# A change to a kernel

A Trainium2 kernel in raw Bass. Each change is traced through the code before it is run; then its result is given, and at the end why.

## The inputs

From the reference program:

~~~python
D_MODEL = 1024
BATCH = 1
SEQ = 256
DEPTH = 2
N_META = 16
D_CONV = 512
CONV_A_WIDTH = 3
DN_HEADS = 4
DN_HEAD_DIM = 128
DN_DIM = DN_HEADS * DN_HEAD_DIM
DN_CONV_WIDTH = 4
DN_CHUNK = 64
D_MIX = D_CONV + DN_DIM
IN_DIM = 3 * D_CONV + 4 * DN_DIM + 2 * DN_HEADS
SWA_HEADS = 16
SWA_KV_HEADS = 4
SWA_HEAD_DIM = 64
SWA_WINDOW = 128
SWA_BLOCK = 128
D_FF = 2816
FFN_CONV_WIDTH = 3
EPS = 1e-6
N_EVEN = (DEPTH + 1) // 2
N_ODD = DEPTH // 2
N_HEADS = 16
HEAD_DIM = D_MODEL // N_HEADS
D_FF_2 = 4 * D_MODEL
N_MIXERS = 2
N_A_LAYERS = (DEPTH + 1) // 2
N_B_LAYERS = DEPTH // 2
NUM_BUCKETS = 32
MAX_DISTANCE = 128
MOBA_BLOCK = 256
MOBA_TOPK = 3
MOBA_Q_CHUNK = 64
DSA_Q_LORA = 256
DSA_KV_LORA = 256
IDX_HEADS = 8
IDX_DIM = 64
DSA_TOPK_MAX = 256
DSA_Q_CHUNK = 128
DSA_IN_DIM = DSA_Q_LORA + DSA_KV_LORA + IDX_DIM + IDX_HEADS
NEG = -1e30
_drawn_inputs = setup_inputs
def setup_inputs(seed=0):
    out = dict(first_inputs(seed))
    for name, value in second_inputs(seed + 1).items():
        if name != "x":
            out[name + "_2"] = value
    return out
def setup_inputs(seed=0):
    import zlib
    import numpy as np
    out = dict(_drawn_inputs(seed))
    spreads = {}
    factors = {'swa_q_norm_w': 5.555,
     'swa_k_norm_w': 5.458,
     'swa_sinks': 8.0,
     'dsa_g_q_2': 3.002,
     'dsa_g_kv_2': 4.969}
    for name, (base, spread) in spreads.items():
        noise = np.random.default_rng([zlib.crc32(name.encode()), seed]).standard_normal(out[name].shape)
        drawn = base * np.exp(spread * noise) if base else spread * noise
        out[name] = __import__('jax').numpy.asarray(drawn.astype(out[name].dtype))
    for name, factor in factors.items():
        out[name] = (out[name] * factor).astype(out[name].dtype)
    return out
~~~

## The kernel

This version passes the check below. Parts that the changes do not touch are left out, as marked.

~~~python
from contextlib import ExitStack
import numpy as np
import concourse.bass as bass
from concourse import mybir
F32 = mybir.dt.float32
F32R = mybir.dt.float32r
ALU = mybir.AluOpType
ACT = mybir.ActivationFunctionType
AX_X = mybir.AxisListType.X
P = 128
D = 1024
KD = D // P
META = 16
SEQ = 256
T = META + SEQ
DFF = 2816
DFF2 = 4096
GATES = DFF // P
# ... lines 19 to 22 left out
HEADS = 16
# ... lines 24 to 27 left out
LINEARS = (
    ("mix_in", 29, KD, 1, 1), ("mix_out", 8, KD, 1, 1),
    ("up0", 2 * GATES, KD, 1, 1), ("down0", 8, GATES, 2, 1),
    ("swa_in", 12, KD, 1, 1), ("swa_out", 8, KD, 1, 1),
    ("up1", 2 * GATES, KD, 1, 1), ("down1", 8, GATES, 2, 1),
    ("moba_in", 24, KD, 1, 1), ("moba_out", 8, KD, 1, 1),
    ("mlp_up0", DFF2 // P, KD, 1, 1), ("mlp_down0", 8, DFF2 // P, 4, 1),
    ("dsa_in", 6, KD, 1, 1), ("dsa_q", 12, 2, 1, 4), ("dsa_kv", 16, 2, 1, 4),
    ("dsa_out", 8, KD, 1, 1),
    ("mlp_up1", DFF2 // P, KD, 1, 1), ("mlp_down1", 8, DFF2 // P, 4, 1),
# ... lines 38 to 41 left out
SLOT = GATES // 2 * P
PARAMS = (("attn_w", 16), ("ffn_w", 16), ("conv_a", 12), ("dn_conv", 48), ("dn_norm", 1),
          ("q_norm", 1), ("k_norm", 1), ("sinks", 16), ("ffn_conv", 2 * 3 * GATES),
          ("ln_attn", 16), ("ln_mlp", 16), ("g_q", 2), ("g_kv", 2), ("final", 8),
          ("a_log", 1), ("dt_bias", 1), ("rel", HEADS))
VLEN = 3 * P
CONSTS = (("ident", P), ("ones", P), ("levels", 7 * P), ("strict", P), ("incl", P),
          ("head64", 40), ("head128", 15), ("onehot", VLEN), ("swa1", T), ("swa0", META + P),
          ("meta", META), ("causal", 2 * P), ("future", VLEN))
# ... lines 51 to 75 left out
def build(nc, x_t, weights, params_d, consts_d, rel_scratch, out_t):
    ctx = ExitStack()
    with ctx:
        sems = {}
        def S(name):
            if name not in sems:
                sems[name] = ctx.enter_context(nc.semaphore(name))
            return sems[name]
# ... lines 84 to 101 left out
        h = sb("h", [P, KD, T])
        x_hi = sb("x_hi", [P, KD, T], F32R)
        x_lo = sb("x_lo", [P, KD, T], F32R)
        y_hi = sb("y_hi", [P, KD, T], F32R)
        y_lo = sb("y_lo", [P, KD, T], F32R)
# ... lines 107 to 119 left out
        relv = sb("relv", [HEADS, VLEN])
        u_at = top[0]
        u_end = words
        a_hi, at = place(u_at, "a_hi", [P, GATES, T], F32R)
        a_lo, _ = place(at, "a_lo", [P, GATES, T], F32R)
        m_hi, at = place(u_at, "m_hi", [P, DFF2 // P, SEQ], F32R)
        m_lo, _ = place(at, "m_lo", [P, DFF2 // P, SEQ], F32R)
        def U(specs, at):
            out = []
            for name, shape in specs:
                t, at = place(at, name, shape)
                out.append(t)
            assert at <= u_end, (specs[-1][0], at, u_end)
            return out
# ... lines 134 to 138 left out
        def prm_col(name, j=0, n=P):
            a = PARAM_AT[name][0] + j
            return prm[0:n, a:a + 1] if isinstance(a, int) else prm[0:n, bass.ds(a, 1)]
        bank = [ctx.enter_context(nc.psum_tensor(f"bank{i}", [P, 512], F32)) for i in range(8)]
        ident = C("ident")
# ... lines 144 to 150 left out
        y_hi_ready, y_lo_ready = S("y_hi_ready"), S("y_lo_ready")
        a_ready, a_hi_ready, a_lo_ready = S("a_ready"), S("a_hi_ready"), S("a_lo_ready")
        acc_done, ms_done, std_done, rstd_done = (S("acc_done"), S("ms_done"), S("std_done"),
                                                  S("rstd_done"))
        loaded = S("loaded")
        h_loaded = [S(f"h_loaded{i}") for i in range(KD // 2)]
        eps_set = S("eps_set")
        dve_own, act_own, pool_own = S("dve_own"), S("act_own"), S("pool_own")
        out_done = S("out_done")
        NORMS = {"mix_in": 0, "up0": 1, "swa_in": 2, "up1": 3, "moba_in": 4, "mlp_up0": 5,
                 "dsa_in": 6, "mlp_up1": 7, "final": 8}
        Y0 = {"mix_out": 0, "swa_out": 8, "moba_out": 16, "dsa_q": 24, "dsa_out": 28}
        A0 = {"down0": 0, "down1": GATES, "mlp_down0": 2 * GATES,
              "mlp_down1": 2 * GATES + DFF2 // P}
        PAIR0 = {"up0": 0, "up1": GATES}
        ACT0 = {"up0": 0, "up1": GATES, "mlp_up0": 2 * GATES, "mlp_up1": 2 * GATES + DFF2 // P}
# ... lines 167 to 169 left out
        RESID = {"mix_out": "up0", "down0": "swa_in", "swa_out": "up1", "down1": "moba_in",
# ... lines 171 to 176 left out
        def cols(name, t=0):
            if name == "swa_out" or (name == "up1" and t % 2 == 0):
                return META - LAG, SEQ + LAG
            return (META, SEQ) if name in SECOND or name in ("up1", "down1") else (0, T)
# ... lines 181 to 194 left out
        fin, = U([("fin", [P, KD, SEQ])], u_at)
# ... lines 196 to 246 left out
        def norm_sum(pe, name):
            k = NORMS[name]
            a, n = (META, SEQ) if name in SECOND or name == "final" else (0, T)
# ... lines 250 to 252 left out
        def pe_linear(pe, name, tiles=None):
# ... lines 254 to 264 left out
            begun, chunk = {"swa_out": (2, SWA_EARLY), "moba_out": (3, MOBA_EARLY)}.get(name, (0, 0))
            for t in range(begun):
                pe_tile(pe, lin, t, ready=ready if t == 0 else None, part=(chunk, KD))
            for t in range(begun, min(4, tiles)):
# ... lines 269 to 272 left out
                if name == "mix_in" and t == 3:
                    pe.wait_ge(loaded, 16)
                    nc.tensor.matmul(bank[7][0:HEADS, 0:VLEN],
# ... lines 276 to 289 left out
        def act_std(act, name):
            k = NORMS[name]
            n = SEQ if name in SECOND or name == "final" else T
            act.wait_ge(ms_done, k + 1)
            nc.scalar.activation(std[:, 0:n], bank[4][:, 0:n], ACT.Sqrt, bias=eps[:, 0:1],
                                 scale=1.0 / D).then_inc(std_done, 1)
        def dve_rstd(dve, name):
            k = NORMS[name]
            n = SEQ if name in SECOND or name == "final" else T
            dve.wait_ge(std_done, k + 1)
            nc.vector.reciprocal(rstd[:, 0:n], std[:, 0:n]).then_inc(rstd_done, 1)
# ... lines 301 to 317 left out
        def pool_squares(pool, c):
# ... lines 319 to 323 left out
            if c == KD - 1:
# ... lines 325 to 372 left out
        def gated_slots(eng, name, slot_a, slot_b):
# ... lines 374 to 376 left out
            with eng.Fori(0, (GATES - 4) // 2) as i:
# ... lines 378 to 380 left out
            for j in (GATES - 2, GATES - 1):
                slot_a(j, 0)
                slot_b(j, 0)
        def conv_w(name, tap, j):
            return prm_col("ffn_conv", (0 if name == "up0" else 3 * GATES) + tap * GATES + j)
        def dve_gated(dve, name):
# ... lines 387 to 427 left out
            product(GATES - 1, 0)
            low(GATES - 1, 0)
        def act_gated(act, name):
# ... lines 431 to 456 left out
            silu(GATES - 1, 0)
            high(GATES - 1, 0)
        (qkv, zs, expb, decb, betab, a_t, qk_t, dm, bt, bv, braw, ba, g1, g2, g3, l2s, l2r, colsb,
# ... lines 460 to 467 stand in the diff
        sqb, _ = place(squares_at, "sqb", [P, 8, T])
        kd, _ = place(squares_at + 2 * 3 * 512, "kd", [P, 3, 512])
        oT = place(where[y_hi.name] + 4 * T, "oT", [P, 4, T])[0]
        pb, _ = place(u_at + 12 * T + 3 * 4 * T, "pb", [P, 2, 512])
        state, _ = place(squares_at + 3 * 3 * 512, "state", [P, 2, 4, P])
        xm, _ = place(u_at + 8 * T, "xm", [P, 2, 512])
        xt, _ = place(u_at + 12 * T + 2 * 4 * T, "xt", [P, 2, 512])
# ... lines 475 to 495 left out
        BC = (bank[0], bank[1], bank[2], bank[7])
# ... lines 497 to 516 left out
        def dve_mix(dve, name):
            lin = LIN[name]
            def conv(t, i, *between):
# ... lines 520 to 522 left out
                for (tap, done), other in zip(taps, between):
                    nc.vector.scalar_tensor_tensor(
                        out=cb[:, t % 2, :], in0=g[:, tap:tap + T], scalar=dn_w(tap, t + 4 * i),
                        in1=cb[:, t % 2, :], op0=ALU.mult, op1=ALU.add).then_inc(done, 1)
                    other()
                    if tap:
                        dve.wait_ge(done, t + 1 + 4 * i)
# ... lines 530 to 542 left out
            def plain(t, dst, n=P):
                wait_tile(dve, lin, t)
                nc.vector.tensor_tensor(dst, tile_bank(lin, t)[0:n, 0:T], rstd[0:n, :],
                                        ALU.mult).then_inc(evac_done, 1)
            def side(k):
# ... lines 548 to 556 left out
                if part == 1 and j:
                    y_low(dve, "mix_out", j - 1, av[:, (j - 1) % 2, :])
# ... lines 559 to 569 left out
                if k == SIDES - 1:
                    y_low(dve, "mix_out", 3, av[:, 1, :])
            mix_slots(dve, slot)
            dve.wait_ge(S("rel_done"), 1)
            nc.vector.tensor_tensor(relv[:], bank[7][0:HEADS, 0:VLEN], C("future", HEADS),
                                    ALU.add).then_inc(S("rel_ready"), 1)
            dve_rest(dve, lin.piece0 + BA + AHEAD)
            conv(QKV - 1, 0, nothing, lambda: plain(BA, braw[:, :], 36), nothing)
# ... lines 578 to 580 left out
            dve_link(dve, nc.vector.tensor_scalar(g3[0:4, :], braw[0:4, :], prm_col("dt_bias", 0, 4), 0.0,
                                                  ALU.add, ALU.max))
# ... lines 583 to 589 stand in the diff
                                             ALU.add).then_inc(S("rows_ready"), 1)
            dve_link(dve, nc.vector.tensor_scalar(g1[32:36, :], g1[32:36, :], 1.0, None, ALU.add))
            nc.vector.reciprocal(ba[32:36, :], g1[32:36, :]).then_inc(S("rows_ready"), 1)
# ... lines 593 to 596 left out
                "p (n k) -> p n k", n=2)).then_inc(S("cols_ready"), 1)
            for hd in range(4):
# ... lines 599 to 605 stand in the diff
                if f == 0:
                    dve.wait_ge(S("mix_silu"), QKV)
                nc.vector.scalar_tensor_tensor(
                    out=qkv[:, f, :], in0=qkv[:, f, :], scalar=P ** -0.5 if f < 4 else 1.0,
                    in1=BC[f % 4][:, 0:T], op0=ALU.mult, op1=ALU.mult).then_inc(S("bc_read"), 1)
# ... lines 611 to 625 left out
            for n, (t0, c) in enumerate(CH):
# ... lines 627 to 633 left out
                nc.vector.tensor_tensor(a3, a3, C("strict", c)[:, 0:c].unsqueeze(1).to_broadcast([c, 4, c]),
# ... lines 635 to 639 left out
                nc.vector.tensor_tensor(q3, q3, C("incl", c)[:, 0:c].unsqueeze(1).to_broadcast([c, 4, c]),
                                        ALU.mult).then_inc(S("qk_t_ready"), 1)
            side(7)
            for level, n in INVERSE:
# ... lines 644 to 647 left out
                if level == 1:
                    dve.wait_ge(bt_ready[n], 1)
                    nc.vector.tensor_tensor(by_head(xt_of(n)[0:c, 0:w]),
                                            ident[0:c, 0:c].unsqueeze(1).to_broadcast([c, 4, c]),
                                            by_head(bt[0:c, n, 0:w]), ALU.subtract).then_inc(xt_ready[n], 1)
# ... lines 653 to 665 left out
            for n, (t0, c) in enumerate(CH):
                if n:
                    dve.wait_ge(S("ks_done"), n)
                    for hd in range(4):
                        hs = slice(hd * P, (hd + 1) * P)
                        ins = nc.vector.scalar_tensor_tensor(
                            out=rr[0:c, hs], in0=bank[0][0:c, hs], scalar=negc[0:c, n, hd:hd + 1],
                            in1=bv[0:c, n, hs], op0=ALU.mult, op1=ALU.add)
# ... lines 674 to 694 left out
            nc.vector.reciprocal(l2r[0:4, :], l2s[0:4, :]).then_inc(S("on_ready"), 1)
            side(15)
            dve.wait_ge(S("oz_ready"), 4)
            for hd in range(4):
                dve.wait_ge(S("on_bc"), hd + 1)
                nc.vector.tensor_tensor(zs[:, hd, :], zs[:, hd, :], bank[4 + hd][:, 0:T],
                                        ALU.mult).then_inc(S("y_ready"), 1)
            for hd in range(4):
                y_low(dve, "mix_out", 4 + hd, zs[:, hd, :])
# ... lines 704 to 707 left out
        def act_mix(act, name):
# ... lines 709 to 727 left out
            def side(k):
# ... lines 729 to 734 left out
                elif part == 0 and j:
                    y_high(act, "mix_out", j - 1, av[:, (j - 1) % 2, :], j)
# ... lines 737 to 740 left out
                if k == SIDES - 1:
                    y_high(act, "mix_out", 3, av[:, 1, :], 4)
# ... lines 743 to 750 left out
            act_link(act, nc.scalar.activation(g1[0:4, :], braw[0:4, :], ACT.Abs,
                                               bias=prm_col("dt_bias", 0, 4)))
            act_link(act, nc.scalar.activation(g1[0:4, :], g1[0:4, :], ACT.Exp, scale=-1.0))
            nc.scalar.activation(g1[32:36, :], braw[32:36, :], ACT.Exp, scale=-1.0)
            nc.scalar.activation(small[0:4, 0:1], prm_col("a_log", 0, 4), ACT.Exp)
            nc.scalar.activation(g2[0:4, :], g1[0:4, :], ACT.Ln, bias=1.0).then_inc(S("gates_act"), 1)
# ... lines 757 to 759 left out
            nc.scalar.activation(l2s[:], bank[5][0:8, 0:T], ACT.Sqrt, bias=eps[0:8, 0:1],
                                 scale=1.0).then_inc(S("l2_std"), 1)
            side(4)
            for hd in range(4):
                act.wait_ge(S("bc_done"), hd + 1)
                nc.scalar.activation(decb[:, hd, :], BC[hd][:, 0:T], ACT.Copy).then_inc(
                    S("decb_ready"), 1)
                nc.scalar.activation(expb[:, hd, :], BC[hd][:, 0:T], ACT.Exp).then_inc(
# ... lines 768 to 780 left out
            for i, (x, n) in enumerate(ROWS):
# ... lines 782 to 786 left out
                for hd in range(4):
                    hs = slice(hd * P, (hd + 1) * P)
                    ins = nc.scalar.activation(
                        (bv if x == 8 else kd)[0:c, n, hs], bank[4 - 4 * (i % 2)][0:c, hs], ACT.Copy,
                        scale=colsb[0:c, n, 32 + hd:33 + hd] if x == 8 else kdc[0:c, n, hd:hd + 1])
                ins.then_inc(S("rows_read"), 1)
            for level, n in INVERSE:
# ... lines 794 to 796 left out
                dst = xm_of(n)[0:c, 0:w] if level == 1 else p_of(n)[0:c, 0:w]
                nc.scalar.activation(dst, INV_BANKS[n][0][0:c, 0:w], ACT.Copy).then_inc(p_ready[n], 1)
# ... lines 799 to 809 left out
            nc.scalar.activation(l2s[0:4, :], bank[5][0:4, 0:T], ACT.Sqrt, bias=eps[0:4, 0:1],
                                 scale=1.0 / P).then_inc(S("on_std"), 1)
            side(15)
            for hd in range(4):
                y_high(act, "mix_out", 4 + hd, zs[:, hd, :], 5 + hd)
# ... lines 815 to 817 left out
            act.wait_ge(S("y_ready"), count)
            nc.scalar.activation(y_hi[:, c, a:a + n], y, ACT.Copy).then_inc(y_hi_ready, 1)
# ... lines 820 to 825 stand in the diff
                                        ALU.mult).then_inc(S("sqk_ready"), 1)
            def glu(j):
# ... lines 828 to 834 left out
            for level, n in INVERSE:
# ... lines 836 to 844 left out
                nc.gpsimd.tensor_tensor(by_head(bt[0:c, n, 0:w]), by_head(a_t[0:c, n, 0:w]),
                                        m.unsqueeze(1).to_broadcast([c, 4, c]),
# ... lines 847 to 852 left out
        def pe_mix(pe, name):
# ... lines 854 to 868 left out
            for n, (t0, c) in enumerate(CH):
                tr = nc.tensor.transpose(bank[6][0:c, n * 36:(n + 1) * 36], ba[0:36, t0:t0 + c],
                                         ident[0:36, 0:36])
            tr.then_inc(S("cols_ps"), 1)
            for b in range(16):
# ... lines 874 to 876 left out
                    pe.wait_ge(S("expb_ready"), b - 4 + 1)
                if b >= 8:
# ... lines 879 to 888 stand in the diff
            for n, (t0, c) in enumerate(CH):
                for x, bk in ((4, bank[n]), (0, bank[5 + n])):
# ... lines 891 to 897 left out
            for i, (x, n) in enumerate(ROWS):
# ... lines 899 to 901 left out
                for hd in range(4):
                    tr = nc.tensor.transpose(bank[4 - 4 * (i % 2)][0:c, hd * P:(hd + 1) * P],
                                             qkv[:, x + hd, t0:t0 + c], ident)
# ... lines 905 to 908 left out
            for level in range(1, 8):
                for n in (1, 2, 0):
# ... lines 911 to 914 left out
                    if level == 1:
                        pe.wait_ge(xt_ready[n], 1)
                        for hd in range(4):
                            hs = slice(hd * c, (hd + 1) * c)
                            mm = nc.tensor.transpose(pbank[0:c, hs], xt_of(n)[0:c, hs], ident[0:c, 0:c])
                    else:
# ... lines 921 to 925 left out
                        for hd in range(4):
                            hs = slice(hd * c, (hd + 1) * c)
                            mm = nc.tensor.matmul(pbank[0:c, hs], bt[0:c, n, hs], xm_of(n)[0:c, hs],
# ... lines 929 to 946 left out
            for n, (t0, c) in enumerate(CH):
# ... lines 948 to 955 left out
                for hd in range(4):
                    hs = slice(hd * P, (hd + 1) * P)
                    mm = nc.tensor.matmul(bank[1][0:c, hs], xt_of(n)[0:c, hd * c:(hd + 1) * c],
                                          rr[0:c, hs] if n else bv[0:c, n, hs], start=True, stop=True)
# ... lines 960 to 987 left out
            mm.then_inc(S("on_sum"), 1)
# ... lines 989 to 996 stand in the diff
            rounds = lin.tiles // 4 - 1
# ... lines 998 to 1003 left out
        def dve_store(dve, name, dst):
            lin = LIN[name]
            n = cols(name)[1]
            def slot(t, i):
# ... lines 1008 to 1011 left out
                nc.vector.tensor_tensor(dst[:, t + 4 * i, :], tile_bank(lin, t)[:, 0:n],
# ... lines 1013 to 1048 left out
        def att_pe(pe, at, before=None, tile=None, rows=None):
            s = at.s
            nb, no = len(at.score_banks), len(at.out_banks)
            def turn(u):
# ... lines 1053 to 1057 left out
                for b, dst, keys, c0 in at.turns:
                    tr = nc.tensor.transpose(bank[b][0:keys, dst:dst + P],
                                             at.sm[:, u % 3, c0:c0 + keys], ident)
                tr.then_inc(s["turned"], 1)
            def values(u):
# ... lines 1063 to 1069 left out
                if rows is not None:
# ... lines 1071 to 1098 left out
            for step in range(HEADS + 3):
# ... lines 1100 to 1106 left out
                if rows is not None and step % 2 == 1:
                    values(step - 3)
                    if step < HEADS:
                        rows(step // 2)
# ... lines 1111 to 1120 left out
        def att_dve(dve, at, extra=None, tile=None, after=None):
            s = at.s
            for step in range(HEADS + 5):
# ... lines 1124 to 1141 left out
                if 0 <= u < HEADS:
# ... lines 1143 to 1147 left out
                    nc.vector.reciprocal(at.st[:, u, 8:10], den).then_inc(s["rec"], 1)
# ... lines 1149 to 1160 left out
        def o_cols(at):
            return (0, T) if at.sink else (META, SEQ)
# ... lines 1163 to 1168 left out
        def att_act(act, at, tile=None, rows=None, after=None):
            s = at.s
            a, n = o_cols(at)
            for step in range(HEADS + 4 + (1 if at.sides else 0)):
# ... lines 1173 to 1188 left out
                if rows is not None and u % 2 == 1 and u < HEADS:
                    rows(u // 2)
# ... lines 1191 to 1267 left out
        def pair_reduce(dve, at, p):
            for j in range(2):
# ... lines 1270 to 1272 left out
                if at.extra:
                    nc.vector.tensor_copy(at.slot(u)[:, at.wa:at.c0 + at.wb + 1:at.wb + 1],
                                          prm_col("sinks", u).to_broadcast([P, 2]))
# ... lines 1276 to 1285 left out
        def pair_norm(dve, at, p):
            for j in range(2):
                u = 2 * p + j
                at.wait(dve, "exp", 2 * u + 2)
                nc.vector.reciprocal(at.st[:, u, 6:8], at.st[:, u, 4:6]).then_inc(at.s["rec"], 1)
                at.wait(dve, "rec", u + 1)
                if at.first:
                    nc.vector.tensor_tensor(
                        smx[:, p % 2, :, HD * j:HD * j + META],
                        at.slot(u)[:, 0:2 * at.c0].rearrange("p (x c) -> p x c", x=2)[:, :, 0:META],
                        at.st[:, u, 6:8].unsqueeze(2).to_broadcast([P, 2, META]), ALU.mult)
# ... lines 1297 to 1301 left out
        def pair_low(dve, at, p):
            dve.wait_ge(y_hi_ready, Y0[at.y] + p + 1)
            nc.vector.tensor_tensor(y_lo[:, p, META:T], OUT_BANK[:, 0:SEQ],
# ... lines 1305 to 1318 left out
        def pair_high(act, at, p):
            at.wait(act, "o", p + 1)
            nc.scalar.activation(y_hi[:, p, META:T], OUT_BANK[:, 0:SEQ], ACT.Copy).then_inc(y_hi_ready, 1)
# ... lines 1322 to 1324 left out
        (qs, sqr, vrow, sm_s, pt_s, ptx, st_s, ks4, kr4, smm, ptm, mst, vmbd, kbd, msv, rqv, msm, rqm,
         halves, sel4, smx) = U([
# ... lines 1327 to 1330 left out
            ("msm", [META, HEADS]), ("rqm", [META, HEADS]), ("halves", [P, HEADS]), ("sel4", [4, 2 * P]), ("smx", [P, 2, 2, P])], u_at)
        swa = Pairs(
            "swa", "swa_out", T, W0, META, 1,
# ... lines 1334 to 1346 left out
        def dve_swa(dve, name):
# ... lines 1348 to 1357 left out
            nc.vector.tensor_copy(sel4[:].rearrange("p (a b) -> p a b", b=HD),
                                  ident[0:4, 0:4].unsqueeze(2).to_broadcast([4, 4, HD]))
# ... lines 1360 to 1364 left out
            nc.vector.reciprocal(kr4[:], ks4[:]).then_inc(S("swa_dve"), 1)
# ... lines 1366 to 1381 left out
            def meta_scores():
                dve.wait_ge(S("meta_pe"), 1)
                dve.wait_ge(S("rq_ready"), HEADS)
                dve_link(dve, nc.vector.tensor_tensor(
                    heads, META_IN[0:META, 0:256].rearrange("p (u k) -> p u k", k=META),
                    rqm[:].unsqueeze(2).to_broadcast([META, HEADS, META]), ALU.mult))
                dve_link(dve, nc.vector.tensor_tensor(
                    heads, heads, C("meta", META).unsqueeze(1).to_broadcast([META, HEADS, META]), ALU.add))
# ... lines 1390 to 1393 left out
                nc.vector.tensor_tensor(heads, heads, mst[:, 0, :].unsqueeze(2).to_broadcast([META, HEADS, META]),
                                        ALU.subtract).then_inc(S("meta_dve"), 1)
            def meta_norm():
# ... lines 1397 to 1399 left out
                dve_link(dve, nc.vector.reciprocal(mst[:, 3, :], mst[:, 2, :]))
                nc.vector.tensor_tensor(heads, heads, mst[:, 3, :].unsqueeze(2).to_broadcast([META, HEADS, META]),
# ... lines 1402 to 1424 left out
        def act_swa(act, name):
# ... lines 1426 to 1451 left out
            for p in range(SWA_STEPS):
# ... lines 1453 to 1457 left out
                if p < HEADS // 2:
                    if p < 6:
                        act_round(act, lin.piece0 + 6 + p + AHEAD)
# ... lines 1461 to 1466 stand in the diff
                    nc.scalar.activation(heads_of(smm), heads_of(smm), ACT.Exp).then_inc(S("meta_act"), 1)
# ... lines 1468 to 1505 left out
        def pe_swa(pe, name):
# ... lines 1507 to 1520 left out
            def extra_turn(p):
# ... lines 1522 to 1524 left out
                for dst, x in ((0, 1), (P, 0)):
                    tr = nc.tensor.transpose(bank[7][:, 2 * P + dst:2 * P + dst + P], smx[:, p % 2, x, :], ident)
# ... lines 1527 to 1544 left out
            for c in range(2):
                for f in range(2):
                    tr = nc.tensor.transpose(bank[6][:, 256 * c + P * f:256 * c + P * (f + 1)],
                                             qs[:, 10 + f, META + P * c:META + P * (c + 1)], ident)
            tr.then_inc(S("swa_pe"), 1)
            pe.wait_ge(S("swa_act"), 1)
            for f in range(2):
                for j in range(2):
                    mm = nc.tensor.matmul(bank[5][HD * j:HD * j + META, P * f + HD * j:P * f + HD * (j + 1)],
                                          qs[:, 10 + f, 0:META], ident[:, HD * j:HD * (j + 1)],
# ... lines 1555 to 1559 left out
            out = LIN["swa_out"]
            def early(c):
                pe.wait_ge(y_lo_ready, Y0["swa_out"] + c + 1)
            for p in range(SWA_STEPS):
# ... lines 1564 to 1585 left out
                if p == 7:
                    pe.wait_ge(S("meta_dve"), 3)
                    for t in range(HEADS // 2):
                        tr = nc.tensor.transpose(META_OUT[:, META * t:META * (t + 1)],
                                                 smm[:, t, :, :].rearrange("p j c -> p (j c)"),
                                                 ident[0:META, 0:META])
# ... lines 1592 to 1594 left out
                        mm = nc.tensor.matmul(META_OUT[:, P + 4 * META * f:P + 4 * META * (f + 1)], vmbd[:, f, :],
                                              ptm[:, 4 * META * f:4 * META * (f + 1)], start=True, stop=True)
# ... lines 1597 to 1605 stand in the diff
            "moba", "moba_out", 2 * P, P, 0, 0,
            lambda p, r, g: qm[r, p, P * g:P * (g + 1)],
            lambda p, r, g: qm[r, 8 + p, 0:P * (g + 1)],
# ... lines 1609 to 1617 stand in the diff
                for j in range(4):
                    f = 4 * (b % 2) + j
                    tr = nc.tensor.transpose(bank[4 + b][:, j * P:(j + 1) * P],
                                             src[:, first + f, P * (b // 2):P * (b // 2 + 1)], ident)
                tr.then_inc(S(sem), 1)
        def act_value_rows(act, dst, sem, ready):
            for b in range(4):
                act.wait_ge(S(sem), b + 1)
                nc.scalar.activation(dst[:, b // 2, 512 * (b % 2):512 * (b % 2 + 1)], bank[4 + b][:],
                                     ACT.Copy).then_inc(S(ready), 1)
        def dve_moba(dve, name):
            lin = LIN[name]
            def tile(t):
                wait_tile(dve, lin, t)
                dst, n = qm[:, 8 * (t % 3) + t // 3, :], SEQ
                if t % 3 == 0:
                    nc.vector.scalar_tensor_tensor(out=dst, in0=tile_bank(lin, t)[:, 0:n],
                                                   scalar=HD ** -0.5, in1=rstd[:, 0:n], op0=ALU.mult,
                                                   op1=ALU.mult).then_inc(evac_done, 1)
                else:
                    nc.vector.tensor_tensor(dst, tile_bank(lin, t)[:, 0:n], rstd[:, 0:n],
# ... lines 1639 to 1645 left out
            dve.wait_ge(S("bias_loaded"), 16)
            for p in range(HEADS // 2):
# ... lines 1648 to 1655 left out
                if more:
                    rest(t)
                    tile(t + 1)
                    rest(t + 1)
                    rest(t + 2)
# ... lines 1661 to 1668 stand in the diff
            round_(0)
            act_std(act, name)
            round_(1)
            round_(2)
            for p in range(HEADS // 2):
# ... lines 1674 to 1678 left out
                nc.scalar.activation(vrow_m[:, :, p * P:(p + 1) * P],
                                     bank[7][:, 0:SEQ].rearrange("p (c k) -> p c k", c=2),
# ... lines 1681 to 1689 left out
        def pe_moba(pe, name):
            lin = LIN[name]
            out = LIN["moba_out"]
            def value_turn(p):
# ... lines 1694 to 1696 left out
                for c in range(2):
                    tr = nc.tensor.transpose(bank[7][:, c * P:(c + 1) * P],
                                             qm[:, 16 + p, c * P:(c + 1) * P], ident)
# ... lines 1700 to 1730 left out
        def dve_mlp(dve, name):
            lin = LIN[name]
            def low(t, i):
                dve.wait_ge(a_hi_ready, ACT0[name] + t + 1 + 4 * i)
                nc.vector.tensor_tensor(m_lo[:, t + 4 * i, :], av[:, t % 2, 0:SEQ],
                                        m_hi[:, t + 4 * i, :].bitcast(F32),
                                        ALU.subtract).then_inc(a_lo_ready, 1)
            def slot(t, i):
# ... lines 1739 to 1742 left out
                nc.vector.scalar_tensor_tensor(out=vr[:, t % 2, 0:SEQ], in0=tile_bank(lin, t)[:, 0:SEQ],
                                               scalar=0.0, in1=rstd[:, 0:SEQ], op0=ALU.max,
# ... lines 1745 to 1749 left out
        def act_mlp(act, name):
# ... lines 1751 to 1757 left out
            def squares(t, i):
                act.wait_ge(evac_done, lin.tile0 + t + 1 + 4 * i)
                nc.scalar.activation(av[:, t % 2, 0:SEQ], vr[:, t % 2, 0:SEQ],
                                     ACT.Square).then_inc(S("mlp_sq"), 1)
                nc.scalar.activation(m_hi[:, t + 4 * i, :], vr[:, t % 2, 0:SEQ],
# ... lines 1763 to 1765 left out
        (ds_, qq, kv, vrow_d, bias_d, sm_d, pt_d, st_d, b2) = U([
            ("ds_", [P, 6, SEQ]), ("qq", [P, 12, SEQ]), ("kv", [P, 16, SEQ]), ("vrow_d", [P, 2, D]),
            ("bias_d", [P, HEADS, 2 * P]), ("sm_d", [P, 3, 3 * P]), ("pt_d", [P, 2, 3 * P]),
            ("st_d", [P, HEADS, 10]), ("b2", [P, 2, 3 * P])], u_at)
        sqd, _ = place(u_at + 18 * SEQ, "sqd", [P, 4, SEQ])
        hs2, after = place(u_at + 18 * SEQ + 4 * SEQ, "hs2", [2, SEQ])
        hr2, _ = place(after, "hr2", [2, SEQ])
        rl, _ = place(u_at + 34 * SEQ + 2 * D + HEADS * 2 * P, "rl", [P, 2, 3 * P])
# ... lines 1774 to 1784 left out
        def dve_dsa(dve, name):
# ... lines 1786 to 1788 left out
            nc.vector.reciprocal(hr2[:], hs2[:]).then_inc(S("c_rec"), 1)
            dve.wait_ge(evac_done, lin.tile0 + 6)
            for f in range(4):
                dve.wait_ge(S("c_bc"), f // 2 + 1)
                nc.vector.scalar_tensor_tensor(
                    out=ds_[:, f, :], in0=ds_[:, f, :], scalar=prm_col("g_q" if f < 2 else "g_kv", f % 2),
                    in1=bank[5 + f // 2][:, 0:SEQ], op0=ALU.mult, op1=ALU.mult).then_inc(S("c_ready"), 1)
# ... lines 1796 to 1800 left out
            for t in range(12):
# ... lines 1802 to 1804 left out
                nc.vector.tensor_scalar(qq[:, t, :], tile_bank(q, t)[:, 0:SEQ],
# ... lines 1806 to 1839 left out
            def bias_ready(dve, u):
                dve.wait_ge(S("b2_ready"), 2 * u + 2)
# ... lines 1842 to 1849 stand in the diff
            for f in range(4):
                act.wait_ge(S("c_ready"), f + 1)
                nc.scalar.activation(y_hi[:, f, META:T], ds_[:, f, :], ACT.Copy).then_inc(y_hi_ready, 1)
# ... lines 1853 to 1858 stand in the diff
                    act.wait_ge(S("score_done"), 2 * hd - 2)
                nc.scalar.activation(rl[:, hd % 2, :], bank[4 + hd % 4][:, 0:3 * P],
# ... lines 1861 to 1863 left out
            for t in range(16):
# ... lines 1865 to 1867 left out
                nc.scalar.activation(kv[:, t, :], tile_bank(kvl, t)[:, 0:SEQ], ACT.Copy).then_inc(evac_done, 1)
            act_value_rows(act, vrow_d, "dv_turned", "dv_ready")
            att_act(act, dsa)
        def pool_dsa(pool, name):
            lin = LIN[name]
            for f in range(4):
                pool.wait_ge(evac_done, lin.tile0 + f + 1)
# ... lines 1875 to 1882 stand in the diff
                                        ALU.add).then_inc(S("b2_ready"), 1)
                nc.gpsimd.tensor_tensor(b2[:, u % 2, 2 * P:3 * P], bias_d[:, u, P:2 * P],
                                        pick[:, 2 * P:3 * P], ALU.add).then_inc(S("b2_ready"), 1)
        def pe_dsa(pe, name):
            pe_linear(pe, name, 5)
            for f in range(4):
                pe.wait_ge(S("sqd_ready"), f + 1)
                g = f // 2
                mm = nc.tensor.matmul(bank[4][0:2, 0:SEQ], C("head128")[:, 7 - g:9 - g], sqd[:, f, :],
# ... lines 1892 to 1895 left out
            for g in range(2):
                nc.tensor.matmul(bank[5 + g][:, 0:SEQ], ident[0:2, g:g + 1].to_broadcast([2, P]), hr2[:],
                                 start=True, stop=True).then_inc(S("c_bc"), 1)
            pe.wait_ge(evac_done, LIN[name].tile0 + 6)
            for g in range(2):
                tr = nc.tensor.transpose(bank[4][:, 8 * g:8 * (g + 1)], ds_[0:8, 5, P * g:P * (g + 1)],
                                         ident[0:8, 0:8])
# ... lines 1903 to 1922 left out
        def dve_final(dve):
            dve_rstd(dve, "final")
            for c in range(KD):
                nc.vector.scalar_tensor_tensor(out=fin[:, c, :], in0=h[:, c, META:T],
                                               scalar=prm_col("final", c), in1=rstd[:, 0:SEQ],
# ... lines 1928 to 1949 left out
        def _(sp):
            def load(lin, g, i=0):
                slot, turn = at_piece(g, i, RING)
                if g >= RING:
                    sp.wait_ge(lo_ready, g - RING + 1 + i * RING)
# ... lines 1955 to 1961 stand in the diff
                lin = LIN[name]
                g = lin.piece0
                if lin is LIN["mix_in"]:
                    load(lin, g)
                    for c in range(0, KD, 2):
                        sp.dma_start(h[:, c:c + 2, :], x_t[c:c + 2].rearrange("c p t -> p c t")
                                     ).then_inc(h_loaded[c // 2], 16)
                    load(lin, g + 1)
                    load(lin, g + 2)
                    sp.dma_start(cst[:, 0:2 * P], consts_d[:, 0:2 * P]).then_inc(S("ones_loaded"), 16)
                    load(lin, g + 3)
# ... lines 1973 to 1983 left out
            for c in range(KD):
                sp.wait_ge(S("final_ready"), c + 1)
                sp.dma_start(out_t[c], fin[:, c, :]).then_inc(out_done, 16)
            sp.wait_ge(out_done, 16 * KD)
        @block.scalar
        def _(act):
            act.dma_start(prm[:], params_d).then_inc(S("prm_loaded"), 16)
            act_round(act, 0)
            act.wait_ge(S("prm_loaded"), 16)
            for c in range(KD):
                act.wait_ge(h_loaded[c // 2], 16)
                act_x_hi(act, "mix_in", c)
            for g in range(1, AHEAD):
                act_round(act, g)
            for c in range(KD):
                nc.scalar.activation(sqb[:, c, :], h[:, c, :], ACT.Square).then_inc(S("x_squared"), 1)
# ... lines 2000 to 2003 left out
        def _(dve):
            nc.vector.memset(eps[:], EPS).then_inc(eps_set, 1)
            nc.vector.memset(gb[:], 0.0).then_inc(eps_set, 1)
            dve_rest(dve, 0)
            dve.wait_ge(S("prm_loaded"), 16)
            for c in range(KD):
                dve.wait_ge(h_loaded[c // 2], 16)
                dve_x_lo(dve, "mix_in", c)
            for g in range(1, AHEAD):
                dve_rest(dve, g)
            dve.wait_ge(S("x_squared"), KD)
# ... lines 2015 to 2036 left out
def constants():
# ... lines 2038 to 2042 left out
    put("ident", (i == j).astype(np.float32))
# ... lines 2044 to 2054 left out
    dist = 2 * P - 1 - np.arange(VLEN)
    hot = (rel_bucket(np.maximum(dist, 0))[None, :] == np.arange(BUCKETS)[:, None]) & (dist >= 0)[None, :]
    put("onehot", hot.astype(np.float32))
    put("future", np.broadcast_to(np.where(dist < 0, NEG, 0.0)[None, :], (HEADS, VLEN)))
# ... lines 2059 to 2079 left out
def lay_out(a):
# ... lines 2081 to 2084 left out
    rates = np.zeros((D, P), np.float32)
# ... lines 2086 to 2091 left out
    mats = {"mix_in": np.concatenate(parts, 1), "mix_out": a["mix_w_out"][0]}
    for n in range(2):
        up = a["ffn_w_up"][n].reshape(D, 2, GATES, P).transpose(0, 2, 1, 3)
        mats[f"up{n}"] = up.reshape(D, 2 * DFF)
# ... lines 2096 to 2098 left out
    wq = a["swa_wq"][0].reshape(D, HEADS, HD)[:, SWA_ORDER].reshape(D, D)
    wk, wv = a["swa_wk"][0], a["swa_wv"][0]
    mats["swa_in"] = np.concatenate([wk, wq[:, :P], wv, wq[:, P:]], 1)
    mats["swa_out"] = a["swa_wo"][0].reshape(HEADS, HD, D)[SWA_ORDER].reshape(D, D)
    qkv_w = a["moba_w_qkv_2"][0].reshape(D, 3, KD, P).transpose(0, 2, 1, 3)
    mats["moba_in"] = qkv_w.reshape(D, 3 * D)
    mats["moba_out"] = a["moba_w_o_2"][0]
    w = a["dsa_w_in_2"][0]
    heads_w = np.zeros((D, P), np.float32)
# ... lines 2108 to 2110 left out
    uk = a["dsa_w_uk_2"][0].transpose(2, 0, 1).reshape(2 * P, D)
    uv = a["dsa_w_uv_2"][0].transpose(1, 0, 2).reshape(2 * P, D)
# ... lines 2113 to 2137 left out
    x_t = np.ascontiguousarray(h0.T).reshape(KD, P, T)
    return x_t, weights, prm
def kernel(**inputs):
# ... lines 2141 to 2148 left out
    rel = nc.dram_tensor("rel_scratch", (HEADS, P, VLEN), F32, kind="Internal").ap()
    out = nc.dram_tensor("out", (KD, P, SEQ), F32, kind="ExternalOutput").ap()
    build(nc, ap["x_t"], {k: ap[f"w_{k}"] for k in weights}, ap["prm"], ap["cst"], rel, out)
    r = run_bass_kernel_spmd(nc, [arrays], core_ids=[0])
    return r.results[0]["out"].reshape(D, SEQ).T[None]
~~~

## The check

Each version is built for the chip and then run in the instruction-level simulator with its race detector on. The run must end, and the outputs must be finite and agree with the reference within bounds. A version can fail by a data race, a semaphore race, a deadlock, NaN or inf, wrong values, a read of memory that it has not written, or a refusal by the build. The simulator fills memory that was never written with NaN and refuses most reads of bytes that still belong to an earlier tile.

## Change 1, to the kernel above

~~~diff
--- before.py
+++ after.py
@@ -460,8 +460,8 @@
          ecol, negc, dlast, kdc, glast) = U([
             ("qkv", [P, 12, T]), ("zs", [P, 4, T]), ("expb", [P, 4, T]), ("decb", [P, 4, T]),
             ("betab", [P, 4, T]), ("a_t", [P, 3, 512]), ("qk_t", [P, 3, 512]), ("dm", [P, 3, 512]),
-            ("bt", [P, 3, 512]), ("bv", [P, 3, 512]), ("braw", [36, T]), ("ba", [36, T]),
-            ("g1", [36, T]), ("g2", [36, T]), ("g3", [36, T]), ("l2s", [8, T]), ("l2r", [8, T]),
+            ("bt", [P, 3, 512]), ("bv", [P, 3, 512]), ("braw", [36, T]), ("ba", [P, T]),
+            ("g1", [36, T]), ("g2", [36, T]), ("g3", [36, T]), ("l2s", [8, T]), ("l2r", [P, T]),
             ("colsb", [P, 3, 36]), ("ecol", [P, 3, 4]), ("negc", [P, 3, 4]), ("dlast", [P, 3, 4]),
             ("kdc", [P, 3, 4]), ("glast", [P, 3, 4])], u_at)
         squares_at = u_at + 12 * T + 4 * 4 * T
@@ -583,7 +583,7 @@
             dve_link(dve, nc.vector.tensor_tensor(g3[0:4, :], g3[0:4, :], g2[0:4, :], ALU.add))
             dve_link(dve, nc.vector.tensor_scalar(g3[0:4, :], g3[0:4, :], small[0:4, 0:1], -1.0,
                                                   ALU.mult, ALU.mult))
-            dve.wait_ge(S("cleared"), 2)
+            dve.wait_ge(S("cleared"), 3)
             for t0, c in CH:
                 nc.vector.tensor_tensor_scan(ba[0:4, t0:t0 + c], C("ones", 4)[:, 0:1].to_broadcast([4, c]),
                                              g3[0:4, t0:t0 + c], 0.0, ALU.mult,
@@ -599,7 +599,7 @@
                 dve.wait_ge(S("bc_done"), 4 + hd + 1)
                 nc.vector.tensor_copy(betab[:, hd, :], BC[hd][:, 0:T]).then_inc(S("bc_read"), 1)
             dve.wait_ge(S("l2_std"), 1)
-            nc.vector.reciprocal(l2r[:], l2s[:]).then_inc(S("l2_ready"), 1)
+            nc.vector.reciprocal(l2r[0:8, :], l2s[:]).then_inc(S("l2_ready"), 1)
             side(5)
             for f in range(8):
                 dve.wait_ge(S("bc_done"), 8 + f + 1)
@@ -820,6 +820,7 @@
         def pool_mix(pool, name):
             nc.gpsimd.memset(ba[:], 0.0).then_inc(S("cleared"), 1)
             nc.gpsimd.memset(colsb[:], 0.0).then_inc(S("cleared"), 1)
+            nc.gpsimd.memset(l2r[:], 0.0).then_inc(S("cleared"), 1)
             for f in range(8):
                 pool.wait_ge(S("mix_silu"), f + 1)
                 nc.gpsimd.tensor_tensor(sqb[:, f, :], qkv[:, f, :], qkv[:, f, :],
@@ -879,10 +880,9 @@
                     pe.wait_ge(S("bc_read"), b - 8 + 1)
                     if b == 8:
                         pe.wait_ge(S("l2_ready"), 1)
-                rows = 36 if b < 8 else 8
                 col = (b, 32 + b - 4, b - 8)[min(b // 4, 2)]
-                nc.tensor.matmul(BC[b % 4][:, 0:T], ident[0:rows, col:col + 1].to_broadcast([rows, P]),
-                                 (ba if b < 8 else l2r)[0:rows, :], start=True,
+                nc.tensor.matmul(BC[b % 4][:, 0:T], ident[:, col:col + 1].to_broadcast([P, P]),
+                                 (ba if b < 8 else l2r)[:], start=True,
                                  stop=True).then_inc(S("bc_done"), 1)
             side(6)
             pe.wait_ge(S("bc_read"), 12)
@@ -989,8 +989,8 @@
             side(15)
             pe.wait_ge(S("on_ready"), 1)
             for hd in range(4):
-                nc.tensor.matmul(bank[4 + hd][:, 0:T], ident[0:4, hd:hd + 1].to_broadcast([4, P]),
-                                 l2r[0:4, :], start=True, stop=True).then_inc(S("on_bc"), 1)
+                nc.tensor.matmul(bank[4 + hd][:, 0:T], ident[:, hd:hd + 1].to_broadcast([P, P]),
+                                 l2r[:], start=True, stop=True).then_inc(S("on_bc"), 1)
         def store_rounds(eng, lin, slot):
             for t in range(4):
                 slot(t, 0)
@@ -1461,6 +1461,9 @@
                     pair_exps(act, swa, p)
                     if p + 1 < HEADS // 2:
                         squares_mean(p + 1)
+                    else:
+                        act.wait_ge(S("rel_stored"), 16)
+                        load_bias(act, bias_m, 0, HEADS)
                 if p == 7:
                     act.wait_ge(S("meta_dve"), 2)
                     nc.scalar.activation(mst[:, 1, :], mst[:, 1, :], ACT.Exp).then_inc(S("meta_act"), 1)
@@ -1597,9 +1600,10 @@
                     mm.then_inc(S("meta_pe"), 1)
             pe.wait_ge(swa.s["max"], swa.before["max"] + 2 * HEADS)
             pe_tile(pe, out, 1, part=(0, SWA_EARLY))
-        qm, vrow_m, bias_m, sm_m, pt_m, st_m = U([
-            ("qm", [P, 24, SEQ]), ("vrow_m", [P, 2, D]), ("bias_m", [P, HEADS, 2 * P]),
-            ("sm_m", [P, 4, 3 * P]), ("pt_m", [P, 2, 2, 3 * P]), ("st_m", [P, HEADS, 8])], u_at)
+        qm, vrow_m, sm_m, pt_m, st_m = U([
+            ("qm", [P, 24, SEQ]), ("vrow_m", [P, 2, D]), ("sm_m", [P, 4, 3 * P]),
+            ("pt_m", [P, 2, 2, 3 * P]), ("st_m", [P, HEADS, 8])], u_at)
+        bias_m, = U([("bias_m", [P, HEADS, 2 * P])], u_at + 2 * GATES * T)
         CAUSAL_TURNS = ((4, 0, P, 2 * P), (4, P, P, 0), (4, 2 * P, P, P))
         MOBA_EARLY = 7
         moba = Pairs(
@@ -1609,9 +1613,9 @@
             lambda p, j, chunk: vrow_m[:, chunk, (2 * p + j) * HD:(2 * p + j + 1) * HD],
             lambda u: bias_m[:, u, :], lambda u: bias_m[:, u, P:2 * P], lambda u, x: 1.0,
             (sm_m, pt_m, st_m))
-        def load_bias(act, dst):
-            act.dma_start(dst[:], bass.AP(rel_scratch.tensor, P - 1,
-                                          [[VLEN - 1, P], [P * VLEN, HEADS], [1, 2 * P]])
+        def load_bias(act, dst, u0, n):
+            act.dma_start(dst[:, u0:u0 + n, :], bass.AP(rel_scratch.tensor, P - 1 + u0 * P * VLEN,
+                                                        [[VLEN - 1, P], [P * VLEN, n], [1, 2 * P]])
                           ).then_inc(S("bias_loaded"), 16)
         def value_rows(pe, src, first, sem):
             for b in range(4):
@@ -1661,8 +1665,6 @@
                     tile(t + 2)
             pair_low(dve, moba, HEADS // 2 - 1)
         def act_moba(act, name):
-            act.wait_ge(S("rel_stored"), 16)
-            load_bias(act, bias_m)
             lin = LIN[name]
             def round_(t):
                 act_round(act, lin.piece0 + t + AHEAD)
@@ -1842,8 +1844,8 @@
             att_dve(dve, dsa, extra=bias_ready)
         def act_dsa(act, name):
             lin = LIN[name]
-            load_bias(act, bias_d)
             act_store(act, name)
+            load_bias(act, bias_d, 0, HEADS // 4)
             act.wait_ge(S("c_sum"), 1)
             nc.scalar.activation(hs2[:], bank[4][0:2, 0:SEQ], ACT.Sqrt, bias=eps[0:2, 0:1],
                                  scale=1.0 / (2 * P)).then_inc(S("c_std"), 1)
@@ -1853,6 +1855,7 @@
             q = LIN["dsa_q"]
             for j in range(q.pieces):
                 act_round(act, q.piece0 + j + AHEAD)
+                load_bias(act, bias_d, (j + 1) * HEADS // 4, HEADS // 4)
             for hd in range(8):
                 act.wait_ge(S("idx_done"), hd + 1)
                 if hd >= 2:
@@ -1875,8 +1878,8 @@
                 nc.gpsimd.tensor_tensor(sqd[:, f, :], ds_[:, f, :], ds_[:, f, :],
                                         ALU.mult).then_inc(S("sqd_ready"), 1)
             pool.wait_ge(S("pick_ready"), 1)
-            pool.wait_ge(S("bias_loaded"), 32)
             for u in range(HEADS):
+                pool.wait_ge(S("bias_loaded"), 32 + 16 * (u // (HEADS // 4)))
                 if u >= 2:
                     dsa.wait(pool, "max", 2 * (u - 2) + 2)
                 nc.gpsimd.tensor_tensor(b2[:, u % 2, 0:2 * P], bias_d[:, u, :], pick[:, 0:2 * P],
@@ -1955,7 +1958,7 @@
                 sp.dma_start(raw[:, slot, 0:lin.width],
                              weights[lin.name][g - lin.piece0 + i * RING]).then_inc(landed[slot], 16)
             for name in ORDER:
-                if name == "mix_out":
+                if name == "swa_out":
                     sp.wait_ge(S("rel_ready"), 1)
                     sp.dma_start(rel_scratch, relv[:].unsqueeze(1).to_broadcast([HEADS, P, VLEN])
                                  ).then_inc(S("rel_stored"), 16)
~~~

### Trace

1. The hunks, in order.
   - `ba` goes from `[36, T]` to `[P, T]` and `l2r` from `[8, T]` to `[P, T]`.
   - The DVE wait on `cleared` goes from 2 to 3.
   - The first reciprocal writes `l2r[0:8, :]`.
   - Pool adds a third memset, of `l2r`, with a third `cleared` increment.
   - The 16 broadcast matmuls into `BC` contract over 128 rows of `ba` or `l2r`. The four `on_bc` matmuls into banks 4 to 7 do the same.
   - `act_swa`, step p = 7, waits `rel_stored` and loads all of `bias_m`.
   - `bias_m` moves to `u_at + 2 * GATES * T`.
   - `load_bias` takes `u0, n`; the load at the head of `act_moba` is removed.
   - `act_dsa` loads `bias_d` in four quarters, all on `bias_loaded`.
   - Pool waits `32 + 16 * (u // 4)` per head.
   - SP stores `rel_scratch` before `swa_out` instead of before `mix_out`.

2. Do all 128 rows of `ba` and `l2r` hold numbers? Pool's `memset(ba[:], 0.0)` and `memset(l2r[:], 0.0)` now cover every row. DVE passes `cleared >= 3` before the scan writes `ba[0:4]`, and later writes `ba[32:36]` and `l2r[0:8]`. Only three increments of `cleared` are printed, and the wait asks for all of them. PE waits `l2_ready` before b = 8, which DVE raises after that wait. The matmuls of `ba` depend on DVE's scan and reciprocal, signalled through `rows_ready`. This closes.

3. Are the values the same? For b = 0, `ident[:, 0]` picks row 0; for b = 5, col = 32 + 1 = 33; for b = 15, col = 7. The remaining rows are zero times zero. In the `on_bc` loop, rows 4 to 7 of `l2r` hold the old finite reciprocals and rows 8 to 127 hold zero; `ident[:, hd]` has zeros there. Operands are fp32 from SBUF partition 0, the output is 272 columns, below 512. This closes.

4. Do the taller tiles hit an alias? Words per partition are unchanged. In the mix layout `a_t` begins at 28T = 7616, the five 1536-word tiles end at 15296, `braw` is 15296 to 15568, `ba` 15568 to 15840, and `l2r` follows `g1`, `g2`, `g3`, `l2s` at 16928 to 17200. `sqb` covers 7616 to 9792, `kd` ends at 12224 and `state` at 13248. None reaches `ba` or `l2r`.

5. Does the new place of `bias_m` fit? `2 * 22 * 272` = 11968 words, plus 16 * 256 = 4096, ends at 16064. `m_lo` already ends at 16384 and the DSA tiles at 17696. The other MoBA tiles take 6144 + 2048 + 1536 + 1536 + 128 = 11392 words, below 11968. `a_hi` and `a_lo` of `up1` and `down1` end exactly at 11968. No overlap appears with either.

6. Can the load at p = 7 overwrite a live SWA tile? The SWA list is placed at `u_at` and its first shapes are left out, so its total cannot be formed. `smx`, the last printed one, is 512 words. The printed lines neither show an overlap nor exclude one; this stays open, and no finding rests on it.

7. Can `act.wait_ge(S("rel_stored"), 16)` deadlock? For p = 0 to 5 Activation calls `act_round(act, lin.piece0 + 6 + p + AHEAD)`, reaching `piece0 + 11 + AHEAD`. `swa_in` has 12 pieces, so with a positive `AHEAD` the last such rounds belong to `swa_out`, whose loads SP issues after the moved store. SP itself waits `rel_ready`, raised in `dve_mix` long before. No cycle appears. `relv` is its own `sb` tile outside the U area, so the later read sees the same bytes.

8. Does MoBA still see its bias? `dve.wait_ge(S("bias_loaded"), 16)` stays in `dve_moba`, and the load at p = 7 is the first increment. Only one DMA on the semaphore is in flight then, because the DSA loads are issued in `act_dsa`. This closes.

9. Are the new DMA patterns right? The DRAM offset is `P - 1 + u0 * P * VLEN` with head step `P * VLEN`. For u0 = 4 that begins at head 4, and the destination `dst[:, 4:8, :]` matches. `dsa_q` has 12 tiles with a last field of 4. If that groups four tiles a piece, there are 3 pieces, so u0 is 4, 8, 12 and all 16 heads are filled. The total is 16 + 4 * 16 = 80, and the last Pool wait is 32 + 16 * 3 = 80. Counts agree.

10. Is the destination `bias_d` free? It lies at 10752 to 14848, over `m_lo`. The first quarter is now issued after `act_store`, later than before, and `dsa_in` follows the residual of `mlp_down0`. `sqd` (4608 to 5632) and `rl` (from 14848) stay clear of it.

11. Which increments can meet Pool's wait for u = 0, value 32? Activation issues quarter 0 with +16, waits `c_sum`, runs the `c_` steps, then in the loop issues quarters 1, 2 and 3, each with `then_inc(S("bias_loaded"), 16)`. No printed line between them waits on `bias_loaded`; the printed waits, `c_sum` and `c_ready`, concern the latent norms, not the DMAs. So all four may be in flight together.

12. Does something hold Pool back from that wait, or Activation back from the later quarters? Pool first passes `pool.wait_ge(S("pick_ready"), 1)`. The selection depends on the indexer scores, whose `rl` activations stand on Activation's stream after the loop, so all four loads are already issued when Pool asks for 32. None of that proves a DMA has landed.

13. Could queue order save it? The Trainium skill's DMA page says that each of up to 16 engines posts its own +1, that completion is not FIFO per issuing engine, and that two DMAs in flight sharing a semaphore let one's early increments fill another's count; it asks for one semaphore per in-flight slot. From 16, the value 32 can be reached by, say, 10 increments of quarter 0 and 6 of quarter 1. Pool would then read `bias_d[:, 0, :]` with nothing ordering quarter 0's write. For u = 4 (48) and u = 8 (64) the same holds. Only 80 at u = 12 requires every increment.

14. Was that true before? The old code issued a single `bias_d` load and waited for 32, with 16 already consumed in MoBA, so the full total was asked for. The split is what creates the ambiguous intermediate thresholds. `h_loaded` with one semaphore per DMA and `landed[slot]` per ring slot keep such loads apart elsewhere.

15. Weighing: the wide contraction, the moved store and the MoBA load show no fault in printed lines; the SWA extent is unresolved. The intermediate waits on `bias_loaded` stand on every schedule as waits that increments of different DMAs can meet. The values might still come out right in simulation, but the detector is expected to report the semaphore first, at Pool's wait for 32 in `pool_dsa`. The remaining doubt is whether the detector treats same-queue DMAs as ordered.

Verdict before the run: it fails with a semaphore race (chance of passing: 20 in 100).

### Result

The version failed with a semaphore race.

~~~text
SemaphoreRace: Pool (I-13792) waits for semaphore $206 bias_loaded >= 32, which can be met by Activation (I-2419) (incremented it to 32) and also by Activation (I-2441) (incremented it to 80): on hardware the wait may pass after either.
~~~

## Trying a fix

Steps 11 to 13 found this fault. Pool's wait is for 32 on `bias_loaded`; Activation's increment to 32 is quarter 0 and that to 80 is quarter 3, `j = 2`. Each later quarter must follow the landing of the one before; one wait in the loop supplies that without another semaphore.

~~~diff
--- before.py
+++ after.py
@@ -1856,4 +1856,5 @@
             for j in range(q.pieces):
                 act_round(act, q.piece0 + j + AHEAD)
+                act.wait_ge(S("bias_loaded"), 32 + 16 * j)
                 load_bias(act, bias_d, (j + 1) * HEADS // 4, HEADS // 4)
             for hd in range(8):
~~~

Activation now waits for 32, 48 and 64 before quarters 1, 2 and 3. Every increment that a Pool wait does not count comes after those it counts. MoBA supplies 16 and quarter 0 the next 16, so each count is reachable and no load depends on Pool's waits on `bias_loaded`. The final 80 stays. The left-out SWA sizes could still hide an overlap with `bias_m`, but the patch adds no tile or semaphore. Chance of passing: 84 in 100.

The patched version passed the check.

The pass confirms that waiting for 32, 48 and 64 before the next load closes the race; the patched version was not run on a chip. It cures the fault with more order than needed. The quarters remain, but no two can be in flight together, and Activation's later work, the `rl` activations included, waits for the first three. One semaphore per quarter would keep that overlap. The printed lines show no other place to mend.

## Why change 1 failed

The deciding rule is in the Trainium skill's DMA page: a DMA's 16 is made of separate engine increments, completion is not FIFO per issuing engine, and two DMAs in flight on one semaphore can fill each other's count. Before the change one `bias_d` load and a wait for the full total protected these lines.

A chip could be harmed too: Pool could add from `bias_d` rows that have not landed (not run).

The trace in hindsight. One sentence of step 3 is false as written: for b = 0 the rows not picked are not all zero times zero, since rows 1 to 3 of `ba` hold scan values and rows 32 to 35 are written too. They are numbers times the zeros of `ident`, so its conclusion stands. Steps 11 to 13 decided the case and hold. The result settles step 15's doubt for this wait: the detector does not take the increments of these loads on `bias_loaded`, issued by one engine, as landing in order. The 80 in the message confirms step 9's conditional three pieces, since 16 + 4 * 16 = 80. Step 12 rested on left-out lines for how the selection is made. Step 6 could not form the SWA total; the patched version keeps both the place of `bias_m` and the load at p = 7, and it passed, which settles that doubt for the simulator only. The trace named no second fault.

To carry over. When one DMA is split into several on one semaphore, check each intermediate threshold: if a later part's increments are ordered neither after that wait nor after the increments that the wait counts, they can fill the count, and the wait does not show that the earlier part has landed. Give each part its own semaphore, issue it only after the count of the parts before it has been waited for, or wait only for the full total.
